# Phase 1 top-k threshold search split between the Scalar and Vector engines, with a correction of the key and the mask finish moved to GpSimd

A Trainium2 kernel in raw Bass, reviewed for correctness before it was run.

## The reference

~~~python
import jax, jax.numpy as jnp
from jax import lax
import numpy as np
D_MODEL = 1024
BATCH = 1
SEQ = 1024
DEPTH = 1
HEAD_DIM = 64
N_HEADS = D_MODEL // HEAD_DIM
N_SB_HEADS = N_HEADS // 2
N_DSA_HEADS = N_HEADS - N_SB_HEADS
SB_WIDTH = N_SB_HEADS * HEAD_DIM
DSA_WIDTH = N_DSA_HEADS * HEAD_DIM
MIX_WIDTH = SB_WIDTH + DSA_WIDTH
KV_LORA = D_MODEL // 4
N_IDX_HEADS = 4
IDX_DIM = 64
TOPK_MAX = 256
Q_BLOCK = 128
D_FF = -(-8 * D_MODEL // (3 * 256)) * 256
RMS_EPS = 1e-6
IN_SIZES = (SB_WIDTH, SB_WIDTH, SB_WIDTH,
            DSA_WIDTH, KV_LORA,
            N_IDX_HEADS * IDX_DIM, IDX_DIM,
            N_IDX_HEADS)
IN_COLS = sum(IN_SIZES)
kernel_name = "hybrid_stickbreak_dsa_adaln_block"
def _rmsnorm(x, gain):
    xf = x.astype(jnp.float32)
    y = xf * lax.rsqrt(jnp.mean(xf * xf, axis=-1, keepdims=True) + RMS_EPS)
    return (y * gain.astype(jnp.float32)).astype(x.dtype)
def _modulate(h, shift, scale):
    return h * (1.0 + scale[:, None, :]) + shift[:, None, :]
def _alibi_slopes(n):
    return 2.0 ** (-8.0 * jnp.arange(1, n + 1, dtype=jnp.float32) / n)
def _stick_breaking_attention(q, k, v):
    B, S, H, dh = q.shape
    scale = dh ** -0.5
    outs = []
    for i in range(S // Q_BLOCK):
        q0, end = i * Q_BLOCK, (i + 1) * Q_BLOCK
        z = jnp.einsum('bthd,bshd->bhts', q[:, q0:end], k[:, :end]).astype(jnp.float32) * scale
        t_pos = q0 + jnp.arange(Q_BLOCK)[:, None]
        s_pos = jnp.arange(end)[None, :]
        causal = s_pos < t_pos
        log_1m_beta = jnp.where(causal, jax.nn.log_sigmoid(-z), 0.0)
        tail = lax.cumsum(log_1m_beta, axis=3, reverse=True) - log_1m_beta
        A = jnp.where(causal, jnp.exp(jax.nn.log_sigmoid(z) + tail), 0.0)
        outs.append(jnp.einsum('bhts,bshd->bthd', A.astype(v.dtype), v[:, :end]))
    return jnp.concatenate(outs, axis=1)
def _dsa_attention(q, k, v, q_idx, k_idx, w_idx, slopes, topk):
    B, S, H, dh = q.shape
    scale = dh ** -0.5
    idx_q_scale = IDX_DIM ** -0.5
    idx_w_scale = N_IDX_HEADS ** -0.5
    b_idx = jnp.arange(B)[:, None, None]
    s_pos = jnp.arange(S)
    def block(i):
        q0 = i * Q_BLOCK
        qb = lax.dynamic_slice_in_dim(q, q0, Q_BLOCK, axis=1)
        qib = lax.dynamic_slice_in_dim(q_idx, q0, Q_BLOCK, axis=1)
        wib = lax.dynamic_slice_in_dim(w_idx, q0, Q_BLOCK, axis=1)
        t_pos = q0 + jnp.arange(Q_BLOCK)
        causal = s_pos[None, :] <= t_pos[:, None]
        idx_logits = jnp.einsum('bthd,bsd->btsh', qib, k_idx).astype(jnp.float32) * idx_q_scale
        score = jnp.einsum('btsh,bth->bts', jax.nn.relu(idx_logits),
                           wib.astype(jnp.float32) * idx_w_scale)
        score = jnp.where(causal[None], score, -jnp.inf)
        _, sel = lax.top_k(score, topk)
        k_sel = k[b_idx, sel]
        v_sel = v[b_idx, sel]
        valid = sel <= t_pos[None, :, None]
        dist = (t_pos[None, :, None] - sel).astype(jnp.float32)
        logits = jnp.einsum('bthd,btkd->bhtk', qb, k_sel).astype(jnp.float32) * scale
        logits = logits - slopes[None, :, None, None] * dist[:, None]
        logits = jnp.where(valid[:, None], logits, -jnp.inf)
        p = jax.nn.softmax(logits, axis=-1)
        return jnp.einsum('bhtk,btkd->bthd', p.astype(v.dtype), v_sel)
    out = lax.map(block, jnp.arange(S // Q_BLOCK))
    return jnp.moveaxis(out, 0, 1).reshape(B, S, H, dh)
def _hybrid_mixer(h, w_in, kv_gain, w_uk, w_uv, sb_out_gain, dsa_out_gain, w_o, slopes, topk):
    B, S, _ = h.shape
    proj = h @ w_in
    sb_q, sb_k, sb_v, dsa_q, kv_lat, idx_q, idx_k, idx_w = jnp.split(
        proj, np.cumsum(IN_SIZES)[:-1], axis=-1)
    sb_heads = lambda t: t.reshape(B, S, N_SB_HEADS, HEAD_DIM)
    o_sb = _stick_breaking_attention(sb_heads(sb_q), sb_heads(sb_k), sb_heads(sb_v))
    kv = _rmsnorm(kv_lat, kv_gain)
    k_d = kv @ w_uk
    v_d = kv @ w_uv
    o_dsa = _dsa_attention(dsa_q.reshape(B, S, N_DSA_HEADS, HEAD_DIM), k_d, v_d,
                           idx_q.reshape(B, S, N_IDX_HEADS, IDX_DIM), idx_k, idx_w,
                           slopes, topk)
    o = jnp.concatenate([_rmsnorm(o_sb.reshape(B, S, SB_WIDTH), sb_out_gain),
                         _rmsnorm(o_dsa.reshape(B, S, DSA_WIDTH), dsa_out_gain)], axis=-1)
    return o @ w_o
def _swiglu(h, w_gate, w_up, w_down):
    return (jax.nn.silu(h @ w_gate) * (h @ w_up)) @ w_down
def setup_inputs(seed: int = 0) -> dict:
    key = jax.random.key(seed)
    ks = jax.random.split(key, 20)
    nrm = lambda k, shape, s: jax.random.normal(k, shape, jnp.float32) * s
    gain = lambda k, shape: 1.0 + nrm(k, shape, 0.02)
    L, D = DEPTH, D_MODEL
    return {
        "x": nrm(ks[0], (BATCH, SEQ, D), 1.0),
        "c": nrm(ks[1], (BATCH, D), 1.0),
        "w_mod": nrm(ks[2], (L, D, 6 * D), 0.5 * D ** -0.5),
        "b_mod": nrm(ks[3], (L, 6 * D), 0.02),
        "norm1_gain": gain(ks[4], (L, D)),
        "norm2_gain": gain(ks[5], (L, D)),
        "w_in": nrm(ks[6], (L, D, IN_COLS), D ** -0.5),
        "kv_gain": gain(ks[7], (L, KV_LORA)),
        "w_uk": nrm(ks[8], (L, KV_LORA, HEAD_DIM), KV_LORA ** -0.5),
        "w_uv": nrm(ks[9], (L, KV_LORA, HEAD_DIM), KV_LORA ** -0.5),
        "sb_out_gain": gain(ks[10], (L, SB_WIDTH)),
        "dsa_out_gain": gain(ks[11], (L, DSA_WIDTH)),
        "w_o": nrm(ks[12], (L, MIX_WIDTH, D), MIX_WIDTH ** -0.5),
        "w_gate": nrm(ks[13], (L, D, D_FF), D ** -0.5),
        "w_up": nrm(ks[14], (L, D, D_FF), D ** -0.5),
        "w_down": nrm(ks[15], (L, D_FF, D), D_FF ** -0.5),
        "w_mod_final": nrm(ks[16], (D, 2 * D), 0.5 * D ** -0.5),
        "b_mod_final": nrm(ks[17], (2 * D,), 0.02),
        "final_gain": gain(ks[18], (D,)),
    }
def reference(x, c, w_mod, b_mod, norm1_gain, norm2_gain, w_in, kv_gain, w_uk, w_uv,
              sb_out_gain, dsa_out_gain, w_o, w_gate, w_up, w_down,
              w_mod_final, b_mod_final, final_gain):
    S = x.shape[1]
    topk = min(TOPK_MAX, S // 4)
    slopes = _alibi_slopes(N_DSA_HEADS)
    c_act = jax.nn.silu(c)
    for l in range(DEPTH):
        mod = c_act @ w_mod[l] + b_mod[l]
        sh1, sc1, g1, sh2, sc2, g2 = jnp.split(mod, 6, axis=-1)
        h = _modulate(_rmsnorm(x, norm1_gain[l]), sh1, sc1)
        x = x + g1[:, None, :] * _hybrid_mixer(h, w_in[l], kv_gain[l], w_uk[l], w_uv[l],
                                               sb_out_gain[l], dsa_out_gain[l], w_o[l],
                                               slopes, topk)
        h = _modulate(_rmsnorm(x, norm2_gain[l]), sh2, sc2)
        x = x + g2[:, None, :] * _swiglu(h, w_gate[l], w_up[l], w_down[l])
    sh_f, sc_f = jnp.split(c_act @ w_mod_final + b_mod_final, 2, axis=-1)
    return _modulate(_rmsnorm(x, final_gain), sh_f, sc_f)
_drawn_inputs = setup_inputs
def setup_inputs(seed=0):
    import zlib
    import numpy as np
    out = dict(_drawn_inputs(seed))
    spreads = {}
    factors = {'norm2_gain': 8.0,
     'kv_gain': 8.0,
     'sb_out_gain': 23.408,
     'dsa_out_gain': 24.233,
     'final_gain': 8.796,
     'b_mod_final': 2.94}
    for name, (base, spread) in spreads.items():
        noise = np.random.default_rng([zlib.crc32(name.encode()), seed]).standard_normal(out[name].shape)
        drawn = base * np.exp(spread * noise) if base else spread * noise
        out[name] = __import__('jax').numpy.asarray(drawn.astype(out[name].dtype))
    for name, factor in factors.items():
        out[name] = (out[name] * factor).astype(out[name].dtype)
    return out
~~~

## The kernel before

This version passed the check below.

Parts that the change does not touch are left out, as marked.

~~~python
from contextlib import ExitStack
import concourse.bass as bass
from concourse import mybir
F32 = mybir.dt.float32
F32R = mybir.dt.float32r
I32 = mybir.dt.int32
ALU = mybir.AluOpType
ACT = mybir.ActivationFunctionType
AX = mybir.AxisListType
P = 128
SEQ = 1024
D = 1024
NT = SEQ // P
KD = D // P
HD = 64
NH = 8
NPAIR = NH // 2
KV = D // 4
NIH = 4
TOPK = 256
FF = 2816
NM = FF // P
EPS = 1e-6
BIG = 1e30
HALF = SEQ // 2
ZCLAMP = 40.0
C_SBQ, C_SBK, C_SBV, C_DQ, C_LAT = 0, 512, 1024, 1536, 2048
C_IQ = C_LAT + KV
C_IK = C_IQ + NIH * HD
IKW = HD + NIH
R_BMOD, R_N1, R_N2, R_KV, R_SBG, R_DG, R_C = 0, 48, 56, 64, 66, 70, 74
NROWS = R_C + KD
def soff(i):
    return P * (i * (i + 1) // 2)
class Kit:
    def __init__(self, nc):
        self.nc, self.used = nc, []
    def sem(self, name):
        self.used.append(self.nc.alloc_semaphore(name=name))
        return self.used[-1]
    def release(self):
        self.nc.clear_and_free_semaphores(self.used)
        self.nc.all_engine_barrier()
        self.used = []
    def sems(self, name, n):
        return [self.sem(f"{name}{i}") for i in range(n)]
def sbuf(nc, ctx, name, shape, dt=F32):
    return ctx.enter_context(nc.sbuf_tensor(name, shape, dt))
def psum(nc, ctx, name, shape, dt=F32):
    return ctx.enter_context(nc.psum_tensor(name, shape, dt))
def phase0(nc, k, g, A):
    with ExitStack() as ctx:
# ... lines 53 to 92 left out
        with nc.Block() as block:
# ... lines 94 to 107 left out
            def _(pool):
# ... lines 109 to 119 left out
                pool.tensor_copy(g.tneg[:], g.tneg_f[:]).then_inc(const_ready, 1)
                pool.tensor_copy(g.dist[:], g.dist_i[:]).then_inc(const_ready, 1)
                pool.tensor_scalar(g.bigid[:], g.ident[:], BIG, None, ALU.mult).then_inc(const_ready, 1)
                pool.tensor_scalar(g.nneg[:], g.ones[:], -1.0, None, ALU.mult).then_inc(const_ready, 1)
                for j in range(2):
                    pool.wait_ge(ssd, 4 * j + 4)
# ... lines 126 to 130 left out
            def _(act):
                act.wait_ge(cols_ready, 1)
                act.activation(g.csil[:], g.cols[:, R_C:R_C + KD], ACT.Silu).then_inc(csil_ready, 1)
                def square(i):
                    act.wait_ge(x_loaded[i], 16)
                    if i >= 2:
                        act.wait_ge(ssd, i - 1)
                    act.activation(junk[:, i % 2], xt[:, i, :], ACT.Square, accum_out=ss[:, i:i + 1]).then_inc(ssd, 1)
                def normalise(i):
                    act.wait_ge(rs, i // 4 + 1)
                    act.activation(xt[:, i, :], xt[:, i, :], ACT.Copy, scale=rstd[:, i:i + 1]).then_inc(xh, 1)
                def modulate(n):
                    t = n % KD
# ... lines 144 to 147 left out
                    act.activation(hf[:, n % 2], ps_t[:, n % 4], ACT.Identity,
                                   bias=g.b1[:, t:t + 1], scale=g.a1[:, t:t + 1]).then_inc(hfs, 1)
                for i in range(4):
                    square(i)
# ... lines 152 to 185 left out
            def _(dve):
# ... lines 187 to 192 left out
                dve.wait_ge(vecT, 1)
                dve.tensor_copy(g.cols[:, 0:NROWS], ps_v[:, 0:NROWS]).then_inc(cols_ready, 1)
                dve.wait_ge(csil_ready, 1)
                for j in range(4):
                    dve.wait_ge(wm_loaded[j % 2], 16 * (j // 2 + 1))
                    dve.tensor_scalar(acc[:, j], wm[:, j % 2, 0], g.csil[:, 0:1], None, ALU.mult).then_inc(chain, 1)
                    for t in range(1, KD):
                        dve.wait_ge(chain, 7 * j + t)
                        dve.scalar_tensor_tensor(out=acc[:, j], in0=wm[:, j % 2, t], scalar=g.csil[:, t:t + 1],
                                                 in1=acc[:, j], op0=ALU.mult, op1=ALU.add)\
                           .then_inc(chain if t < KD - 1 else accd, 1)
                dve.wait_ge(modm, 4)
                dve.tensor_tensor(mb[:], ps_m[:, 0:16], g.cols[:, 0:16], ALU.add).then_inc(mbs, 1)
                dve.wait_ge(mbs, 1)
                dve.tensor_copy(g.b1[:], mb[:, 0:8]).then_inc(ab, 1)
# ... lines 208 to 225 left out
def phase1(nc, k, g, A, scr):
    with ExitStack() as ctx:
        raw = sbuf(nc, ctx, "win_raw", [P, 2, KD, P])
        wh = sbuf(nc, ctx, "win_hi", [P, 2, KD, P], F32R)
        wl = sbuf(nc, ctx, "win_lo", [P, 2, KD, P], F32R)
        evf = sbuf(nc, ctx, "proj_full", [P, 2, SEQ])
        evh = sbuf(nc, ctx, "proj_hi", [P, 2, SEQ], F32R)
        evl = sbuf(nc, ctx, "proj_lo", [P, 2, SEQ], F32R)
        rl = sbuf(nc, ctx, "relu", [P, 2, SEQ])
        junk = sbuf(nc, ctx, "cmp_junk", [P, soff(NT)], mybir.dt.uint8)
        lath = sbuf(nc, ctx, "lat_hi", [P, 2, SEQ], F32R)
        latl = sbuf(nc, ctx, "lat_lo", [P, 2, SEQ], F32R)
        wkr = sbuf(nc, ctx, "wukv_raw", [P, 2, P])
        wks = sbuf(nc, ctx, "wukv", [P, 2, P])
        wkh = sbuf(nc, ctx, "wukv_hi", [P, 2, P], F32R)
        wkl = sbuf(nc, ctx, "wukv_lo", [P, 2, P], F32R)
        ssv = sbuf(nc, ctx, "kv_ssv", [P, NT])
        cnt = sbuf(nc, ctx, "cnt", [P, 8])
        need = sbuf(nc, ctx, "need", [P, 8])
        key = sbuf(nc, ctx, "key", [P, 8], I32)
        bit = sbuf(nc, ctx, "bit", [P, 8], I32)
        cand = sbuf(nc, ctx, "cand", [P, 8], I32)
        sg = sbuf(nc, ctx, "sg", [P, 8], I32)
        thr = sbuf(nc, ctx, "thr", [P, 8], I32)
        keep = sbuf(nc, ctx, "keep", [P, 8], I32)
        with ExitStack() as c:
            qis = sbuf(nc, c, "qidx_stack", [P, NIH, SEQ], F32R)
            kih = sbuf(nc, c, "kidx_hi2", [P, SEQ], F32R)
            kil = sbuf(nc, c, "kidx_lo2", [P, SEQ], F32R)
        with ExitStack() as c:
            gt = sbuf(nc, c, "gt", [P, SEQ])
            eq = sbuf(nc, c, "eq", [P, SEQ])
            cum = sbuf(nc, c, "cum", [P, SEQ])
        ps_p = psum(nc, ctx, "ps_proj", [P, 2, SEQ])
        ps_s = psum(nc, ctx, "ps_score", [P, 2, SEQ])
        raw_loaded = k.sems("win_loaded", 2)
        whi = k.sem("win_hi_ready")
        wlo = k.sem("win_lo_ready")
        proj = k.sem("proj_done")
        full = k.sem("proj_full_ready")
        hi = k.sem("proj_hi_ready")
        lo = k.sem("proj_lo_ready")
        spill = k.sems("proj_spilled", 2)
        wtr = k.sem("idxw_transposed")
        wtk = k.sem("idxw_ready")
        sqr = k.sem("lat_squared")
        zs = k.sem("idx_logits")
        rel = k.sem("idx_relu")
        scd = k.sem("score_summed")
        dgm = k.sem("diag_masked")
        kvw = k.sem("wukv_loaded")
        kvs = k.sem("wukv_scaled")
        kvh = k.sem("wukv_hi_ready")
        kvl = k.sem("wukv_lo_ready")
        ssm = k.sem("lat_ss_summed")
        ssn = k.sem("lat_ss_scaled")
        rkv = k.sem("lat_rstd_ready")
        kvp = k.sem("kv_projected")
        kvt = k.sem("kv_tok_ready")
        vdh = k.sem("vd_hi_ready")
        vdl = k.sem("vd_lo_ready")
        ktr = k.sem("kd_transposed")
        kfl = k.sem("kd_full_ready")
        kdh = k.sem("kd_hi_ready")
        kdl = k.sem("kd_lo_ready")
        kdup = k.sem("kd_doubled")
        tk = k.sem("topk_chain")
        sl = k.sem("select_chain")
        m01 = k.sem("first_blocks")
        w_in = A["w_in"][0].rearrange("(t p) n -> p t n", p=P)
        fixed = (C_IQ, C_IQ + P, C_IK, C_LAT, C_LAT + P)
        T_IKW, T_LAT, N1, NL = 2, 3, 5, 16
        units = [(i, h) for i in range(2, NT) for h in range(NIH)]
        base_spill = (128, 64)
        width = lambda n: IKW if n == T_IKW else P
        with nc.Block() as block:
            @block.sync
            def _(sp):
                def load(i, n):
                    if n >= 2:
                        sp.wait_ge(wlo, i + (n - 1))
                    c = fixed[n] if n < N1 else P * (n - N1)
                    src = w_in[:, :, bass.ds(i * P + c, P)] if n >= N1 else w_in[:, :, c:c + width(n)]
                    sp.dma_start(raw[:, n % 2, :, 0:width(n)], src).then_inc(raw_loaded[n % 2], 16)
                def stack_q(n):
                    for part, ready, top in ((evh, hi, 0), (evl, lo, HD)):
                        sp.wait_ge(ready, n + 1)
                        for j in range(2):
# ... lines 314 to 346 left out
                for s in range(2):
                    sp.wait_ge(spill[s], base_spill[s] + 16 * NL)
            @block.scalar
            def _(act):
                def w_hi(i, n):
# ... lines 352 to 355 left out
                    act.activation(wh[:, n % 2, :, 0:w], raw[:, n % 2, :, 0:w], ACT.Copy).then_inc(whi, 1)
                def evac(i, n, scale):
                    m = width(n)
                    act.wait_ge(proj, i + (n + 1))
                    if n >= 2:
                        act.wait_ge(lo, i + (n - 1))
                    act.activation(evf[0:m, n % 2], ps_p[0:m, n % 2], ACT.Copy, scale=scale).then_inc(full, 1)
                def e_hi(i, n, dst=None, spills=0):
                    m = width(n)
                    act.wait_ge(full, i + (n + 1))
                    if n >= N1 or spills:
                        act.wait_ge(spill[n % 2], i * 16 + spills)
                    act.activation(evh[0:m, n % 2] if dst is None else dst, evf[0:m, n % 2], ACT.Copy).then_inc(hi, 1)
                w_hi(0, 0)
                w_hi(0, 1)
# ... lines 371 to 375 left out
                act.activation(g.wtok[:], ps_s[:, 0, 0:NIH * NT].rearrange("p (a b) -> p a b", b=NIH),
                               ACT.Copy, scale=0.5).then_inc(wtk, 1)
                act.wait_ge(kvw, 32)
                for t in range(2):
                    act.activation(wks[:, t], wkr[:, t], ACT.Copy, scale=g.cols[:, R_KV + t:R_KV + t + 1]).then_inc(kvs, 1)
                act.wait_ge(kvs, 2)
                act.activation(wkh[:], wks[:], ACT.Copy).then_inc(kvh, 1)
# ... lines 383 to 393 left out
                e_hi(0, T_LAT + 1, dst=lath[:, 1])
                for t in range(2):
                    act.wait_ge(scd, len(units) - 1 + t)
                    act.activation(rl[:, t], evf[:, (T_LAT + t) % 2], ACT.Square).then_inc(sqr, 1)
                act.wait_ge(ssm, 1)
                act.activation(ssv[:], ps_s[:, 0, 0:NT], ACT.Copy, scale=1.0 / KV).then_inc(ssn, 1)
                act.wait_ge(kvp, 1)
                act.wait_ge(rkv, 1)
                for i in range(NT):
                    act.activation(rl[:, 0, P * i:P * i + P], ps_s[:, 1, P * i:P * i + P], ACT.Copy,
                                   scale=g.rkv[:, i:i + 1]).then_inc(kvt, 1)
                act.wait_ge(kvt, NT)
                act.activation(g.vd[:, :, 0:HD], rl[:, 0].rearrange("p (b d) -> p b d", b=NT)[:, :, HD:P],
                               ACT.Copy).then_inc(vdh, 1)
                act.wait_ge(ktr, 1)
                act.activation(rl[0:HD, 1], ps_s[0:HD, 0], ACT.Copy).then_inc(kfl, 1)
                for top in (0, HD):
                    act.activation(g.kdh[top:top + HD], ps_s[0:HD, 0], ACT.Copy).then_inc(kdh, 1)
                def step(i, j):
                    evac(i, N1 + j, g.qscale[:, bass.ds(i + j, 1)])
                    e_hi(i, N1 + j, spills=base_spill[(N1 + j) % 2])
                with act.Fori(0, NL - 2, 2) as i:
                    for j in range(2):
                        w_hi(i, N1 + 2 + j)
                        step(i, j)
                for j in range(2):
                    step(NL - 2, j)
            @block.gpsimd
            def _(pool):
                def w_lo(i, n):
                    w = width(n)
                    pool.wait_ge(whi, i + (n + 1))
                    if n >= 2:
                        pool.wait_ge(proj, i + (n - 1))
                    pool.tensor_tensor(wl[:, n % 2, :, 0:w], raw[:, n % 2, :, 0:w],
                                       wh[:, n % 2, :, 0:w].bitcast(F32), ALU.subtract).then_inc(wlo, 1)
                def e_lo(i, n, dst=None, high=None, spills=0):
                    m = width(n)
                    pool.wait_ge(hi, i + (n + 1))
                    if n >= N1 or spills:
                        pool.wait_ge(spill[n % 2], i * 16 + spills)
                    pool.tensor_tensor(evl[0:m, n % 2] if dst is None else dst, evf[0:m, n % 2],
                                       (evh[0:m, n % 2] if high is None else high).bitcast(F32),
                                       ALU.subtract).then_inc(lo, 1)
                w_lo(0, 0)
                w_lo(0, 1)
                for n in range(3):
                    w_lo(0, n + 2)
# ... lines 442 to 446 left out
                for i in range(2):
                    s = g.score[:, soff(i):soff(i + 1)]
                    pool.tensor_copy(s, g.dist[:, SEQ - P * (i + 1):SEQ]).then_inc(m01, 1)
                for i in range(NT):
                    if i < 2:
# ... lines 452 to 454 left out
                    s = g.score[:, soff(i + 1) - P:soff(i + 1)]
                    pool.affine_select(out=s, in_=s, compare_op=ALU.is_ge, fill=-BIG if i < 2 else -3e38,
                                       base=0, pattern=[[-1, P]], channel_multiplier=1).then_inc(dgm, 1)
                w_lo(0, 6)
                e_lo(0, T_LAT + 1, dst=latl[:, 1], high=lath[:, 1])
                pool.wait_ge(ssn, 1)
                pool.tensor_scalar(ssv[:], ssv[:], 1.0, EPS, ALU.mult, ALU.add).then_inc(ssn, 1)
                pool.wait_ge(ssn, 2)
                pool.tensor_tensor(g.rkv[:], ssv[:], g.nhalf[:], ALU.pow).then_inc(rkv, 1)
                pool.wait_ge(vdh, 1)
                pool.tensor_tensor(g.vd[:, :, HD:P], rl[:, 0].rearrange("p (b d) -> p b d", b=NT)[:, :, HD:P],
                                   g.vd[:, :, 0:HD].bitcast(F32), ALU.subtract).then_inc(vdl, 1)
                pool.wait_ge(kfl, 1)
                pool.wait_ge(kdh, 1)
                pool.tensor_tensor(g.kdl[0:HD], rl[0:HD, 1], g.kdh[0:HD].bitcast(F32), ALU.subtract).then_inc(kdl, 1)
                with pool.Fori(0, NL - 2, 2) as i:
                    for j in range(2):
                        w_lo(i, N1 + 2 + j)
                        e_lo(i, N1 + j, spills=base_spill[(N1 + j) % 2])
                for j in range(2):
                    e_lo(NL - 2, N1 + j, spills=base_spill[(N1 + j) % 2])
            @block.tensor
            def _(pe):
                def project(i, n):
                    pe.wait_ge(wlo, i + (n + 1))
                    if n >= 2:
                        pe.wait_ge(full, i + (n - 1))
                    s, m = n % 2, width(n)
                    tile_products(pe, ps_p[0:m, s], wh[:, s, :, 0:m], wl[:, s, :, 0:m], g.hTh, g.hTl).then_inc(proj, 1)
                for n in range(3):
                    project(0, n)
                pe.wait_ge(full, T_IKW + 1)
                for i in range(NT):
                    last = pe.transpose(ps_s[:, 0, NIH * i:NIH * i + NIH], evf[HD:IKW, 0, P * i:P * i + P],
                                        g.ident[HD:IKW, HD:IKW])
                last.then_inc(wtr, 1)
                project(0, T_LAT)
                pe.wait_ge(wtk, 1)
                pe.wait_ge(spill[0], 128)
                pe.wait_ge(spill[1], 64)
                for u, (i, h) in enumerate(units):
                    if u >= 2:
                        pe.wait_ge(rel, u - 1)
# ... lines 498 to 520 left out
                pe.wait_ge(kvt, NT)
                for i in range(NT):
                    last = pe.transpose(ps_s[:, 0, P * i:P * i + P], rl[:, 0, P * i:P * i + P], g.ident[:])
                last.then_inc(ktr, 1)
                with pe.Fori(0, NL, 2) as i:
                    for j in range(2):
                        project(i, N1 + j)
            @block.vector
            def _(dve):
                for u, (i, h) in enumerate(units):
                    w = P * (i + 1)
                    s = g.score[:, soff(i):soff(i + 1)]
                    dve.wait_ge(rel, u + 1)
                    if h == 0:
                        dve.tensor_scalar(s, rl[:, u % 2, 0:w], g.wtok[:, i, 0:1], None, ALU.mult).then_inc(scd, 1)
                    else:
                        dve.wait_ge(scd, u)
                        dve.scalar_tensor_tensor(out=s, in0=rl[:, u % 2, 0:w], scalar=g.wtok[:, i, h:h + 1], in1=s,
                                                 op0=ALU.mult, op1=ALU.add).then_inc(scd, 1)
                dve.memset(bit[:], 1 << 30).then_inc(tk, 1)
                dve.wait_ge(dgm, NT)
                def counts(at, done):
                    for i in range(2, NT):
                        w = slice(soff(i), soff(i + 1))
                        last = dve.tensor_scalar(junk[:, w], g.score[:, w], at(i - 2), None, ALU.is_ge, ALU.add,
                                                 accum_out=cnt[:, i - 2:i - 1])
                    last.then_inc(done, 1)
                NB = NT - 2
                b = slice(0, NB)
                counts(lambda i: 0.0, tk)
                dve.wait_ge(tk, 2)
                dve.tensor_scalar(key[:, b], cnt[:, b], float(TOPK), -2.0 ** 31, ALU.is_lt, ALU.mult).then_inc(tk, 1)
                with dve.Fori(0, 31) as n:
                    dve.wait_ge(tk, n * 8 + 3)
                    dve.tensor_tensor(cand[:, b], key[:, b], bit[:, b], ALU.bitwise_or).then_inc(tk, 1)
                    dve.wait_ge(tk, n * 8 + 4)
                    dve.tensor_scalar(sg[:, b], cand[:, b], 31, 0x7FFFFFFF, ALU.arith_shift_right,
                                      ALU.bitwise_and).then_inc(tk, 1)
                    dve.wait_ge(tk, n * 8 + 5)
                    dve.tensor_tensor(thr[:, b], cand[:, b], sg[:, b], ALU.bitwise_xor).then_inc(tk, 1)
                    dve.wait_ge(tk, n * 8 + 6)
                    counts(lambda i: thr[:, i:i + 1].bitcast(F32), tk)
                    dve.wait_ge(tk, n * 8 + 7)
                    dve.tensor_scalar(keep[:, b], cnt[:, b], float(TOPK), -1.0, ALU.is_ge, ALU.mult).then_inc(tk, 1)
                    dve.wait_ge(tk, n * 8 + 8)
                    dve.tensor_tensor(keep[:, b], keep[:, b], bit[:, b], ALU.bitwise_and).then_inc(tk, 1)
                    dve.wait_ge(tk, n * 8 + 9)
                    dve.tensor_tensor(key[:, b], key[:, b], keep[:, b], ALU.bitwise_or).then_inc(tk, 1)
                    dve.tensor_scalar(bit[:, b], bit[:, b], 1, None, ALU.logical_shift_right).then_inc(tk, 1)
                dve.wait_ge(tk, 31 * 8 + 3)
                dve.tensor_scalar(sg[:, b], key[:, b], 31, 0x7FFFFFFF, ALU.arith_shift_right,
                                  ALU.bitwise_and).then_inc(tk, 1)
                dve.wait_ge(tk, 31 * 8 + 4)
                dve.tensor_tensor(thr[:, b], key[:, b], sg[:, b], ALU.bitwise_xor).then_inc(tk, 1)
                dve.wait_ge(tk, 31 * 8 + 5)
                done = [0]
                def then(ins):
                    ins.then_inc(sl, 1)
                    done[0] += 1
                    dve.wait_ge(sl, done[0])
                for i in range(2, NT):
                    w = P * (i + 1)
                    s = g.score[:, soff(i):soff(i + 1)]
                    t = thr[:, i - 2:i - 1].bitcast(F32)
                    o = slice(i - 2, i - 1)
                    dve.tensor_scalar(gt[:, 0:w], s, t, None, ALU.is_gt, ALU.add, accum_out=cnt[:, o])
                    then(dve.tensor_scalar(eq[:, 0:w], s, t, None, ALU.is_equal))
                    dve.tensor_scalar(need[:, o], cnt[:, o], -1.0, float(TOPK), ALU.mult, ALU.add)
                    then(dve.tensor_tensor_scan(cum[:, 0:w], eq[:, 0:w], eq[:, 0:w], 0.0, ALU.add, ALU.max))
                    then(dve.scalar_tensor_tensor(out=eq[:, 0:w], in0=cum[:, 0:w], scalar=need[:, o],
                                                  in1=eq[:, 0:w], op0=ALU.is_le, op1=ALU.mult))
                    then(dve.tensor_tensor(gt[:, 0:w], gt[:, 0:w], eq[:, 0:w], ALU.add))
                    then(dve.tensor_scalar(gt[:, 0:w], gt[:, 0:w], -1.0, BIG, ALU.add, ALU.mult))
                    then(dve.tensor_tensor(s, gt[:, 0:w], g.dist[:, SEQ - w:SEQ], ALU.add))
def phase2(nc, k, g, scr):
    GRP = [[(G, b) for b in range(4 * G + 3, -1, -1)] for G in range(2)]
    HU = sum(len(x) for x in GRP)
    NU = 2 * HU
    units = [(j, G, b) for j in range(2) for grp in GRP for G, b in grp]
    off = lambda G, b: P * max(0, b - 4 * G)
    first = {}
    n = 0
    for G in range(2):
        for b in range(4 * G + 4):
            first[G, b] = n - off(G, b)
            n += HALF - off(G, b)
    diag = [b >= 4 * G for j, G, b in units]
    ZS = 5
    with ExitStack() as ctx:
        qh = sbuf(nc, ctx, "sb_q_hi2", [P, 2, SEQ], F32R)
        ql = sbuf(nc, ctx, "sb_q_lo2", [P, 2, SEQ], F32R)
        ks = sbuf(nc, ctx, "sb_k_stack", [P, 2, SEQ], F32R)
        vt = sbuf(nc, ctx, "sb_vT_stack", [P, 2, SEQ])
        vs = sbuf(nc, ctx, "sb_v", [P, 2, NT, P], F32R)
        ph = sbuf(nc, ctx, "sp_hi", [P, n], F32R)
# ... lines 616 to 641 left out
        od = k.sem("o_stored")
        def at(u):
            return 0 <= u < NU
        def sl(u):
            j, G, b = units[u]
            return slice(off(G, b), HALF)
# ... lines 648 to 652 left out
        with nc.Block() as block:
            @block.sync
            def _(sp):
                scr2 = scr.rearrange("t x p n -> (t x p) n")
                def load(i, ahead, j):
                    for dst, t0, parts in ((qh, 0, (0, 0)), (ql, 0, (1, 1)), (ks, 4, (0, 1)), (vt, 8, (0, 1))):
                        for x in range(2):
                            d = dst[HD * x:HD * x + HD, j]
                            r = (2 * t0 + ahead + parts[x]) * P + HD * j
                            src = scr2[r:r + HD, :] if i is None else scr2[bass.ds(i * P + r, HD), :]
                            sp.dma_start(d if dst is vt else d.bitcast(F32), src).then_inc(loaded[j], 16)
                load(None, 0, 0)
                load(None, 0, 1)
# ... lines 666 to 670 left out
            def _(act):
                act.sem_inc(ar, ZS)
                act.preload_act_table_set("natural_log_exp_and_others")
                with act.Fori(0, NH // 2) as it:
                    def step(s):
# ... lines 676 to 682 left out
                        if at(u):
                            act.wait_ge(cl, it * NU + (u + 1))
                            act.activation(e[:, u % 2, sl(u)], e[:, u % 2, sl(u)], ACT.Exp).then_inc(ex, 1)
                        u = s - 3
                        if at(u):
                            act.wait_ge(cum, it * NU + (u + 6))
                            act.wait_ge(alr, it * NU + (u + 1))
                            act.activation(a[:, u % 2, sl(u)], z[:, u % ZS, sl(u)], ACT.Exp).then_inc(ar, 1)
                        u = s
                        if at(u):
                            act.wait_ge(ex, it * NU + (u + 1))
                            act.activation(e[:, u % 2, sl(u)], e[:, u % 2, sl(u)], ACT.Ln, bias=1.0).then_inc(ln, 1)
                        u = s - 6
                        if at(u) and group_end(u):
# ... lines 697 to 720 left out
            def _(dve):
                dve.sem_inc(mx, 2)
                dve.sem_inc(od, 2)
                with dve.Fori(0, NH // 2) as it:
                    for s in range(-1, NU + 7):
                        u = s - 4
                        if at(u):
                            dve.wait_ge(ar, it * NU + (u + 1 + ZS))
                            dve.wait_ge(vd, it * NU + (u + 1))
                            dve.tensor_copy(ah[:, u % 2, sl(u)], a[:, u % 2, sl(u)]).then_inc(ahr, 1)
                        u = s - 1
                        if at(u):
# ... lines 733 to 737 left out
                            dve.wait_ge(cum, it * NU + (u + 1))
                            dve.tensor_copy(ph[:, psl(u)], sp_[:, u % 2, sl(u)]).then_inc(phr, 1)
                        u = s + 1
                        if at(u):
                            dve.wait_ge(z_rdy, it * NU + (u + 1))
                            dve.wait_ge(mx, it * NU + (u + 1))
                            dve.tensor_scalar(e[:, u % 2, sl(u)], z[:, u % ZS, sl(u)], ZCLAMP, None, ALU.min).then_inc(cl, 1)
                        u = s - 6
                        if at(u) and group_end(u):
# ... lines 747 to 805 left out
def phase3(nc, k, g, A, scr, vecs):
# ... lines 807 to 813 left out
    NU, NC = len(units), len(chunks)
    last_chunk = [max(q for q in range(NC) if chunks[q][0] == u) for u in range(NU)]
    TS = 4
    with ExitStack() as ctx:
# ... lines 818 to 866 left out
        STEPS = NH // 2
        NPOOL = len(mods) - NH
        def of(u):
            return [q for q in range(NC) if chunks[q][0] == u]
        with nc.Block() as block:
# ... lines 872 to 912 left out
            def _(pool):
                for c in range(NPOOL):
                    pool.wait_ge(wm_loaded[c % 2], 16 * (c // 2 + 1))
                    pool.tensor_scalar(acc[:, c], wm[:, c % 2, 0], g.csil[:, 0:1], None, ALU.mult).then_inc(chain, 1)
                    for t in range(1, KD):
                        n = 7 * c + t - 1
# ... lines 919 to 932 left out
            def _(act):
                act.sem_inc(ex, 2)
                with act.Fori(0, NH // 2) as it:
                    for s in range(NU + 3):
                        if s < NU:
                            j, i = units[s]
                            w = P * (i + 1)
                            act.wait_ge(tt, it * NU + (s + 3))
                            act.wait_ge(td, it * NC + (last_chunk[s - 2] + 2 if s >= 2 else 1))
                            act.activation(pe_[:, s % 2, 0:w], nl[:, s % 2, 0:w], ACT.Exp, scale=-1.0,
                                           bias=nm[:, s % 2:s % 2 + 1], accum_out=sm[:, s % 4:s % 4 + 1]).then_inc(ex, 1)
                        for q in of(s - 1):
                            w = P * chunks[q][4]
                            act.wait_ge(td, it * NC + (q + 2))
                            act.wait_ge(vd, it * NC + (q + 1))
                            act.activation(th[:, q % TS, 0:w], tr[:, q % 2, 0:w], ACT.Copy).then_inc(thr, 1)
                        u = s - 3
                        if u >= 0:
# ... lines 951 to 953 left out
                            act.activation(tmp[:, u % 2], o[:, u % 2, HD:P], ACT.Copy,
                                           scale=rs[:, u % 4:u % 4 + 1]).then_inc(f1, 1)
            @block.vector
            def _(dve):
# ... lines 958 to 960 left out
                with dve.Fori(0, NH // 2) as it:
# ... lines 962 to 965 left out
                    for s in range(-1, NU + 3):
# ... lines 967 to 976 left out
                        for q in of(s - 1):
                            w = P * chunks[q][4]
                            dve.wait_ge(thr, it * NC + (q + 1))
                            dve.tensor_tensor(tl[:, q % TS, 0:w], tr[:, q % 2, 0:w], th[:, q % TS, 0:w].bitcast(F32),
                                              ALU.subtract).then_inc(tlr, 1)
# ... lines 982 to 993 left out
                        if 0 <= s < NU:
# ... lines 995 to 999 left out
                            else:
                                dve.wait_ge(accp, it * (2 * KD - 2) + (KD - 1) * c + t)
                                ins = dve.scalar_tensor_tensor(out=x, in0=wm[:, 2 + c, t], scalar=g.csil[:, t:t + 1],
                                                               in1=x, op0=ALU.mult, op1=ALU.add)
                            ins.then_inc(accp if t < KD - 1 else accv, 1)
                dve.wait_ge(colm, 1)
                dve.tensor_tensor(mb[:], z[:, 0, 0:16], g.cols[:, 24:40], ALU.add).then_inc(mbs, 1)
                dve.wait_ge(mbs, 1)
                dve.tensor_copy(g.b2[:], mb[:, 0:8]).then_inc(mbs, 1)
# ... lines 1009 to 1071 left out
def phase4(nc, k, g, A, vecs):
    NF = 2 * KD
    with ExitStack() as ctx:
# ... lines 1075 to 1116 left out
        with nc.Block() as block:
# ... lines 1118 to 1126 left out
            def _(act):
# ... lines 1128 to 1132 left out
                for i in range(NT):
                    if i >= 2:
                        act.wait_ge(dss, i - 1)
                    act.activation(hf[:, i % 2], g.otok[:, i], ACT.Square, accum_out=ss[:, i:i + 1]).then_inc(dss, 1)
                for n in range(4):
                    square_sb(n)
# ... lines 1139 to 1145 left out
                for i in range(NT):
                    act.wait_ge(drs, 1)
                    act.activation(g.otok[:, i], g.otok[:, i], ACT.Copy, scale=ss[:, i:i + 1]).then_inc(dsc, 1)
                    if i % 2:
                        w_hi(2 + i // 2)
                for h in range(2):
                    for f in range(4):
# ... lines 1153 to 1156 left out
                        act.activation(hf[:, n % 2], ps_t[:, f % 2], ACT.Copy,
                                       scale=g.cols[:, R_DG + f:R_DG + f + 1]).then_inc(hfd, 1)
                    if h == 0:
                        for t in range(6, KD):
                            w_hi(t)
                for i in range(NT):
# ... lines 1163 to 1165 left out
                    act.activation(g.otok[:, 0:2], g.x1[:, i].rearrange("p (a n) -> p a n", a=2), ACT.Square,
                                   accum_out=g.ss2[:, i:i + 1]).then_inc(s2, 1)
            @block.gpsimd
            def _(pool):
# ... lines 1170 to 1226 left out
            def _(dve):
# ... lines 1228 to 1241 left out
                for h in range(2):
                    dve.wait_ge(srs, 1)
                    for b in range(4):
                        n = 4 * h + b
                        if n >= 2:
                            dve.wait_ge(spr, n - 1)
                        dve.tensor_scalar(sq[:, b % 2, 0:P], g.ident[:], rc[:, n:n + 1], None, ALU.mult).then_inc(dgr, 1)
                    dve.wait_ge(spr, 4 * h + 4)
                    if h == 1:
# ... lines 1251 to 1280 left out
def phase5(nc, k, g, A, vecs, out):
    MC = 2
    NCH = NM // MC
    UN = 2 * MC
    half = lambda h: slice(HALF * h, HALF * h + HALF)
    with ExitStack() as ctx:
# ... lines 1287 to 1341 left out
        ND = 2 * NT
        with nc.Block() as block:
            @block.sync
            def _(sp):
# ... lines 1346 to 1367 left out
                for i in range(NT):
                    sp.wait_ge(op if i % 2 else od, i // 2 + 1)
                    sp.dma_start(ob[i], g.x1[:, i]).then_inc(stored, 16)
                sp.wait_ge(stored, 16 * NT)
            @block.scalar
            def _(act):
# ... lines 1374 to 1377 left out
                def gate(it, u):
                    act.wait_ge(gu, it * UN + (u + 1 + 4))
                    act.wait_ge(gat, it * UN + (u + 1))
                    act.activation(sg[:, u % 2], ps_g[:, u % 2], ACT.Silu).then_inc(sil, 1)
                def d_hi(it):
                    act.wait_ge(dsc, it + 1)
# ... lines 1384 to 1386 left out
                for h in range(2):
                    for b in range(4):
                        i = 4 * h + b
                        if h == 1:
                            act.wait_ge(tr, KD)
                        act.activation(xh[:, b], g.x1[:, i], ACT.Copy, scale=rstd[:, i:i + 1]).then_inc(xhr, 1)
                    for t in range(KD):
                        n = KD * h + t
# ... lines 1395 to 1397 left out
                        act.activation(sg[:, n % 2], ps_d[:, n % 4], ACT.Identity, bias=g.b2[:, t:t + 1],
                                       scale=g.a2[:, t:t + 1]).then_inc(hfr, 1)
                        if n in (2, 4):
                            w_hi(0, n // 2 - 1)
# ... lines 1402 to 1487 left out
            def _(dve):
# ... lines 1489 to 1533 left out
                LAG = 2
# ... lines 1535 to 1542 left out
def emit(nc, A, out, upto=9):
    with ExitStack() as ctx:
        k = Kit(nc)
        scr = nc.dram_tensor("scr_qkv", [16, 2, P, SEQ], F32, kind="Internal").ap()
        vecs = nc.dram_tensor("scr_vectors", [4, D], F32, kind="Internal").ap()
# ... lines 1548 to 1556 left out
        with ExitStack() as co:
            with ExitStack() as c03:
# ... lines 1559 to 1582 left out
                g.osb = co.enter_context(nc.sbuf_tensor("o_sbT", [P, NPAIR, SEQ], F32, side="right"))
                g.otok = co.enter_context(nc.sbuf_tensor("o_dtok", [P, NT, NH * HD], F32, side="right"))
# ... lines 1585 to 1595 left out
_INS = ["x", "c", "w_mod", "b_mod", "norm1_gain", "norm2_gain", "w_in", "kv_gain", "w_uk", "w_uv", "sb_out_gain",
        "dsa_out_gain", "w_o", "w_gate", "w_up", "w_down", "w_mod_final", "b_mod_final", "final_gain"]
_OUTS = [((1, SEQ, D), "float32")]
def kernel(**inputs):
# ... lines 1600 to 1605 left out
    for name in _INS:
        a = _np.ascontiguousarray(inputs[name])
        arrays[f"in_{name}_dram"] = a
        args[name] = nc.dram_tensor(f"in_{name}_dram", a.shape, _mybir.dt.from_np(a.dtype), kind="ExternalInput").ap()
    out = nc.dram_tensor("out_0_dram", _OUTS[0][0], _mybir.dt.float32, kind="ExternalOutput").ap()
# ... lines 1611 to 1614 left out
~~~

## The change

The bitwise threshold search of the sparse-attention selection runs 31 rounds of counting, and all of the counting sat on the Vector engine. The change gives four of the six score blocks to the Scalar engine. It sums `Sign(thr - score)` there, interleaved with the projection loop it already runs, while the Vector engine counts the two widest blocks. A single count after the search adds one to a key when the sign sum fell one step short. GpSimd turns the selection into the additive mask, double-buffered against the Vector engine.

~~~diff
--- before.py
+++ after.py
@@ -27,8 +27,9 @@
 C_SBQ, C_SBK, C_SBV, C_DQ, C_LAT = 0, 512, 1024, 1536, 2048
 C_IQ = C_LAT + KV
 C_IK = C_IQ + NIH * HD
 IKW = HD + NIH
+NACT = 4
 R_BMOD, R_N1, R_N2, R_KV, R_SBG, R_DG, R_C = 0, 48, 56, 64, 66, 70, 74
 NROWS = R_C + KD
 def soff(i):
     return P * (i * (i + 1) // 2)
@@ -246,15 +247,18 @@
         bit = sbuf(nc, ctx, "bit", [P, 8], I32)
         cand = sbuf(nc, ctx, "cand", [P, 8], I32)
         sg = sbuf(nc, ctx, "sg", [P, 8], I32)
         thr = sbuf(nc, ctx, "thr", [P, 8], I32)
-        keep = sbuf(nc, ctx, "keep", [P, 8], I32)
+        keep = sbuf(nc, ctx, "keep", [P, 8])
+        kbit = sbuf(nc, ctx, "kept_bit", [P, 8], I32)
+        half16 = sbuf(nc, ctx, "key_halves", [P, 3, 8], I32)
+        lim = sbuf(nc, ctx, "cnt_limit", [P, 8])
         with ExitStack() as c:
             qis = sbuf(nc, c, "qidx_stack", [P, NIH, SEQ], F32R)
             kih = sbuf(nc, c, "kidx_hi2", [P, SEQ], F32R)
             kil = sbuf(nc, c, "kidx_lo2", [P, SEQ], F32R)
         with ExitStack() as c:
-            gt = sbuf(nc, c, "gt", [P, SEQ])
+            gt = sbuf(nc, c, "gt", [P, 2, SEQ])
             eq = sbuf(nc, c, "eq", [P, SEQ])
             cum = sbuf(nc, c, "cum", [P, SEQ])
         ps_p = psum(nc, ctx, "ps_proj", [P, 2, SEQ])
         ps_s = psum(nc, ctx, "ps_score", [P, 2, SEQ])
@@ -288,8 +292,13 @@
         kfl = k.sem("kd_full_ready")
         kdh = k.sem("kd_hi_ready")
         kdl = k.sem("kd_lo_ready")
         kdup = k.sem("kd_doubled")
+        cb = k.sem("signs_summed")
+        lims = k.sem("limits_set")
+        selr = k.sem("selection_ready")
+        selb = k.sem("selection_scaled")
+        seld = k.sem("distances_placed")
         tk = k.sem("topk_chain")
         sl = k.sem("select_chain")
         m01 = k.sem("first_blocks")
         w_in = A["w_in"][0].rearrange("(t p) n -> p t n", p=P)
@@ -411,13 +420,25 @@
                     act.activation(g.kdh[top:top + HD], ps_s[0:HD, 0], ACT.Copy).then_inc(kdh, 1)
                 def step(i, j):
                     evac(i, N1 + j, g.qscale[:, bass.ds(i + j, 1)])
                     e_hi(i, N1 + j, spills=base_spill[(N1 + j) % 2])
+                def count(first):
+                    act.wait_ge(tk, first + 6)
+                    for c in range(NACT):
+                        w = slice(soff(c + 2), soff(c + 3))
+                        last = act.activation(junk[:, w].bitcast(mybir.dt.int8), g.score[:, w], ACT.Sign, scale=-1.0,
+                                              bias=thr[:, c:c + 1].bitcast(F32), accum_out=cnt[:, c:c + 1])
+                    last.then_inc(cb, 1)
                 with act.Fori(0, NL - 2, 2) as i:
                     for j in range(2):
+                        for b in range(3):
+                            count(i * (3 * 8) + (3 * j + b) * 8)
                         w_hi(i, N1 + 2 + j)
                         step(i, j)
                 for j in range(2):
+                    if j == 0:
+                        for b in range(3 * (NL - 2), 31):
+                            count(8 * b)
                     step(NL - 2, j)
             @block.gpsimd
             def _(pool):
                 def w_lo(i, n):
@@ -472,8 +493,16 @@
                         w_lo(i, N1 + 2 + j)
                         e_lo(i, N1 + j, spills=base_spill[(N1 + j) % 2])
                 for j in range(2):
                     e_lo(NL - 2, N1 + j, spills=base_spill[(N1 + j) % 2])
+                for n, i in enumerate(range(NT - 1, 1, -1)):
+                    w = P * (i + 1)
+                    x = gt[:, n % 2, 0:w]
+                    pool.wait_ge(selr, n + 1)
+                    pool.tensor_scalar(x, x, -1.0, BIG, ALU.add, ALU.mult).then_inc(selb, 1)
+                    pool.wait_ge(selb, n + 1)
+                    pool.tensor_tensor(g.score[:, soff(i):soff(i + 1)], x, g.dist[:, SEQ - w:SEQ], ALU.add)\
+                        .then_inc(seld, 1)
             @block.tensor
             def _(pe):
                 def project(i, n):
                     pe.wait_ge(wlo, i + (n + 1))
@@ -538,18 +567,22 @@
                         dve.scalar_tensor_tensor(out=s, in0=rl[:, u % 2, 0:w], scalar=g.wtok[:, i, h:h + 1], in1=s,
                                                  op0=ALU.mult, op1=ALU.add).then_inc(scd, 1)
                 dve.memset(bit[:], 1 << 30).then_inc(tk, 1)
                 dve.wait_ge(dgm, NT)
-                def counts(at, done):
-                    for i in range(2, NT):
+                def counts(at, done, op=ALU.is_ge, cols=range(NT - 2)):
+                    for i in (c + 2 for c in cols):
                         w = slice(soff(i), soff(i + 1))
-                        last = dve.tensor_scalar(junk[:, w], g.score[:, w], at(i - 2), None, ALU.is_ge, ALU.add,
+                        last = dve.tensor_scalar(junk[:, w], g.score[:, w], at(i - 2), None, op, ALU.add,
                                                  accum_out=cnt[:, i - 2:i - 1])
                     last.then_inc(done, 1)
                 NB = NT - 2
                 b = slice(0, NB)
+                for c in range(NB):
+                    n = P * (c + 3)
+                    dve.memset(lim[:, c:c + 1], float(n - 2 * TOPK if c < NACT else n - TOPK)).then_inc(lims, 1)
                 counts(lambda i: 0.0, tk)
                 dve.wait_ge(tk, 2)
+                dve.wait_ge(lims, NB)
                 dve.tensor_scalar(key[:, b], cnt[:, b], float(TOPK), -2.0 ** 31, ALU.is_lt, ALU.mult).then_inc(tk, 1)
                 with dve.Fori(0, 31) as n:
                     dve.wait_ge(tk, n * 8 + 3)
                     dve.tensor_tensor(cand[:, b], key[:, b], bit[:, b], ALU.bitwise_or).then_inc(tk, 1)
@@ -558,41 +591,62 @@
                                       ALU.bitwise_and).then_inc(tk, 1)
                     dve.wait_ge(tk, n * 8 + 5)
                     dve.tensor_tensor(thr[:, b], cand[:, b], sg[:, b], ALU.bitwise_xor).then_inc(tk, 1)
                     dve.wait_ge(tk, n * 8 + 6)
-                    counts(lambda i: thr[:, i:i + 1].bitcast(F32), tk)
+                    counts(lambda i: thr[:, i:i + 1].bitcast(F32), tk, ALU.is_lt, range(NACT, NB))
                     dve.wait_ge(tk, n * 8 + 7)
-                    dve.tensor_scalar(keep[:, b], cnt[:, b], float(TOPK), -1.0, ALU.is_ge, ALU.mult).then_inc(tk, 1)
+                    dve.wait_ge(cb, n + 1)
+                    dve.tensor_tensor(keep[:, b], cnt[:, b], lim[:, b], ALU.is_le).then_inc(tk, 1)
                     dve.wait_ge(tk, n * 8 + 8)
-                    dve.tensor_tensor(keep[:, b], keep[:, b], bit[:, b], ALU.bitwise_and).then_inc(tk, 1)
+                    dve.tensor_tensor(kbit[:, b], keep[:, b], bit[:, b], ALU.mult).then_inc(tk, 1)
                     dve.wait_ge(tk, n * 8 + 9)
-                    dve.tensor_tensor(key[:, b], key[:, b], keep[:, b], ALU.bitwise_or).then_inc(tk, 1)
+                    dve.tensor_tensor(key[:, b], key[:, b], kbit[:, b], ALU.bitwise_or).then_inc(tk, 1)
                     dve.tensor_scalar(bit[:, b], bit[:, b], 1, None, ALU.logical_shift_right).then_inc(tk, 1)
                 dve.wait_ge(tk, 31 * 8 + 3)
-                dve.tensor_scalar(sg[:, b], key[:, b], 31, 0x7FFFFFFF, ALU.arith_shift_right,
-                                  ALU.bitwise_and).then_inc(tk, 1)
-                dve.wait_ge(tk, 31 * 8 + 4)
-                dve.tensor_tensor(thr[:, b], key[:, b], sg[:, b], ALU.bitwise_xor).then_inc(tk, 1)
-                dve.wait_ge(tk, 31 * 8 + 5)
                 done = [0]
                 def then(ins):
                     ins.then_inc(sl, 1)
                     done[0] += 1
                     dve.wait_ge(sl, done[0])
-                for i in range(2, NT):
+                def threshold():
+                    then(dve.tensor_scalar(sg[:, b], key[:, b], 31, 0x7FFFFFFF, ALU.arith_shift_right,
+                                           ALU.bitwise_and))
+                    then(dve.tensor_tensor(thr[:, b], key[:, b], sg[:, b], ALU.bitwise_xor))
+                threshold()
+                a = slice(0, NACT)
+                low, high, carry = (half16[:, x, a] for x in range(3))
+                counts(lambda i: thr[:, i:i + 1].bitcast(F32), sl, ALU.is_gt, range(NACT))
+                done[0] += 1
+                dve.wait_ge(sl, done[0])
+                then(dve.tensor_scalar(kbit[:, a], cnt[:, a], float(TOPK), None, ALU.is_ge))
+                then(dve.tensor_scalar(low, key[:, a], 0xFFFF, None, ALU.bitwise_and))
+                then(dve.tensor_tensor(low, low, kbit[:, a], ALU.add))
+                then(dve.tensor_scalar(carry, low, 16, None, ALU.logical_shift_right))
+                then(dve.tensor_scalar(high, key[:, a], 16, None, ALU.arith_shift_right))
+                then(dve.tensor_tensor(high, high, carry, ALU.add))
+                then(dve.tensor_scalar(high, high, 16, None, ALU.logical_shift_left))
+                then(dve.tensor_scalar(low, low, 0xFFFF, None, ALU.bitwise_and))
+                then(dve.tensor_tensor(key[:, a], high, low, ALU.bitwise_or))
+                threshold()
+                then(dve.tensor_scalar(sg[:, b], thr[:, b], 0x7F800000, None, ALU.bitwise_and))
+                then(dve.tensor_scalar(sg[:, b], sg[:, b], 0, -1, ALU.is_gt, ALU.mult))
+                then(dve.tensor_tensor(thr[:, b], thr[:, b], sg[:, b], ALU.bitwise_and))
+                for n, i in enumerate(range(NT - 1, 1, -1)):
                     w = P * (i + 1)
+                    x = gt[:, n % 2, 0:w]
                     s = g.score[:, soff(i):soff(i + 1)]
                     t = thr[:, i - 2:i - 1].bitcast(F32)
                     o = slice(i - 2, i - 1)
-                    dve.tensor_scalar(gt[:, 0:w], s, t, None, ALU.is_gt, ALU.add, accum_out=cnt[:, o])
+                    if n >= 2:
+                        dve.wait_ge(seld, n - 1)
+                    dve.tensor_scalar(x, s, t, None, ALU.is_gt, ALU.add, accum_out=cnt[:, o])
                     then(dve.tensor_scalar(eq[:, 0:w], s, t, None, ALU.is_equal))
                     dve.tensor_scalar(need[:, o], cnt[:, o], -1.0, float(TOPK), ALU.mult, ALU.add)
                     then(dve.tensor_tensor_scan(cum[:, 0:w], eq[:, 0:w], eq[:, 0:w], 0.0, ALU.add, ALU.max))
                     then(dve.scalar_tensor_tensor(out=eq[:, 0:w], in0=cum[:, 0:w], scalar=need[:, o],
                                                   in1=eq[:, 0:w], op0=ALU.is_le, op1=ALU.mult))
-                    then(dve.tensor_tensor(gt[:, 0:w], gt[:, 0:w], eq[:, 0:w], ALU.add))
-                    then(dve.tensor_scalar(gt[:, 0:w], gt[:, 0:w], -1.0, BIG, ALU.add, ALU.mult))
-                    then(dve.tensor_tensor(s, gt[:, 0:w], g.dist[:, SEQ - w:SEQ], ALU.add))
+                    dve.tensor_tensor(x, x, eq[:, 0:w], ALU.add).then_inc(selr, 1)
+                    dve.wait_ge(selr, n + 1)
 def phase2(nc, k, g, scr):
     GRP = [[(G, b) for b in range(4 * G + 3, -1, -1)] for G in range(2)]
     HU = sum(len(x) for x in GRP)
     NU = 2 * HU
~~~

## The check

The check is the build for the chip, then a run in the instruction-level simulator with its race detector on. The run must end, and the outputs must be finite and agree with the reference within bounds. The ways it can end:

A. it passes
B. a data race: two accesses to the same memory (SBUF, PSUM or DRAM) that nothing orders, a PSUM bank conflict among them
C. a semaphore race: a wait that different increments can meet, or an increment or clear that is not ordered with a wait and can change what the wait sees
D. deadlock or hang: instructions wait on each other for ever, whether the build finds the cycle, the simulator stops, or the run times out
E. NaN or inf turns up in an output or on the way
F. wrong values: finite, but they differ from the reference by more than the check allows
G. a read of memory that was never written or still holds another tile's data, or an access out of bounds
H. the build refuses the kernel: no space, an operand or instruction that the hardware rules do not allow, or a check of the builder such as low-precision accumulation
I. the chip stops the program with an error

## The review, before the run

**Rounds on the Scalar engine against rounds on the Vector engine (least trusted).** The Vector engine runs `with dve.Fori(0, 31) as n`.
- `tk` is 3 on entry: the memset, the zero count and the first key. Each trip adds 8, so it ends at 30*8 + 11 = 251.
- The old version added two more increments after the loop. The new `threshold()` increments `sl` instead, so 251 is final, and no other engine raises `tk`.

The Scalar engine calls `count(i * (3 * 8) + (3 * j + b) * 8)` with `b` in `range(3)`, inside `act.Fori(0, NL - 2, 2)` and `for j in range(2)`.
- `NL` is 16, so `i` takes 0, 2, ..., 12: seven trips of two steps of three counts, which is 42 rounds.
- The round number is 3(i + j) + b and runs from 0 to 41, but only 0 to 30 exist.
- The tail `range(3 * (NL - 2), 31)` is `range(42, 31)`, which is empty. The tail can only add missing rounds and cannot remove surplus ones.
- Two rounds per step would give 28 in the loop and three in the tail.

At i=10, j=0, b=0 the round is 30. It waits for 246, which is reached.
At b=1 the wait is 240 + 8 + 6 = 254 against a final 251, so the Scalar engine never passes it.

The rest then stops:
- `w_hi` for tile 12 is never issued, so GpSimd waits on `whi` in `w_lo`.
- The Tensor engine waits on `wlo` for tile 12, and the sync queue's later loads and spills starve.
- GpSimd never reaches its new mask loop, so `seld` stays 0. The Vector engine stops in the selection at n=2 on `dve.wait_ge(seld, n - 1)`.

No line closes this suspicion.

**Could something fail earlier?**
- `cnt`: the Scalar engine writes columns 0–3 after `tk` reaches 8n+6. The Vector engine reads them after `dve.wait_ge(cb, n + 1)`. The next write waits for the following round's `thr`, which comes after `keep`. Ordered.
- `thr`: rewritten only after the `cb` wait, when the Scalar engine has finished reading it. Ordered.
- `junk`: the two engines take disjoint blocks in the loop. The initial and final counts are ordered by `tk` and `cb`.
- `g.score`: the Scalar engine's reads follow `dve.wait_ge(dgm, NT)` through `tk`. GpSimd's overwrites follow `selr`.
- `gt`: two slots, reused behind `seld >= n - 1`. `gt`, `eq` and `cum` need 16 KiB, the same size as the freed `qis`. The Tensor engine finished reading `qis` before the score chain ended.
- `lims`: six increments and a wait for `NB` = 6, so `lim` is written before use.
- `sl`, `selr`, `selb` and `seld` each have one incrementing engine and matching counts. No ambiguous wait found.

**Numerics of the split.** The Trainium skill's "ScalarE: Activation LUTs" gives an activation as func(scale*in + bias), so the sum is (less than) − (greater than).
- Keeping a bit when the sum is at most n−512 means eq + 2·gt ≥ 512.
- With eq=1 and gt=255 the true key fails and the key below it passes. The later `is_gt` count then finds 256 and adds one. Ties with enough equal values stay put.
- The 16-bit split keeps the add below 2^24.
- The Vector blocks use n−256 with `is_lt`, which equals the old test for non-NaN thresholds. Reachable candidates are not NaN with bounded scores and more than 256 valid entries per row.
- `keep * bit` multiplies 0 or 1 by a power of two, which is exact.

**Build.** The new tiles are small. The int8 view of `junk` and the pointer bias look legal. A refusal is a small residual risk.

Chances: A 2%, B 1%, C 1%, D 93%, E 0.3%, F 1%, G 0.4%, H 1%, I 0.3%.

Forecast: D

## The result

The version deadlocked.

~~~text
DeadlockException: Deadlock detected!
simulate(): machine quiescent with 19 timeline(s) still parked — deadlock:
  core 0 I-1435: parked on SemWait { wait: SyncWait { sync_type: semaphore, id: 133, ant_name: Some("win_lo_ready"), wait_mode: sem_ge_reg, wait_value: None, wait_reg: Some("PE_tmp_1431") }, receive_overhead_ns: 12 }
  core 0 I-1727: parked on SemWait { wait: SyncWait { sync_type: semaphore, id: 167, ant_name: Some("distances_placed"), wait_mode: sem_ge_imm, wait_value: Some(1), wait_reg: None }, receive_overhead_ns: 7 }
  core 0 I-1728: parked on DeviceAcquire { device: Engine { engine: DVE, component: WAIT_STAGE }, role: OTHER, parts: DeviceParts { mask: 65535, mode: 0 } }
  core 0 I-1730: parked on DeviceAcquire { device: Engine { engine: DVE, component: WAIT_STAGE }, role: OTHER, parts: DeviceParts { mask: 65535, mode: 0 } }
  core 0 I-1731: parked on DeviceAcquire { device: Engine { engine: DVE, component: WAIT_STAGE }, role: OTHER, parts: DeviceParts { mask: 65535, mode: 0 } }
  core 0 I-1733: parked on DeviceAcquire { device: Engine { engine: DVE, component: WAIT_STAGE }, role: OTHER, parts: DeviceParts { mask: 65535, mode: 0 } }
  core 0 I-1735: parked on DeviceAcquire { device: Engine { engine: DVE, component: WAIT_STAGE }, role: OTHER, parts: DeviceParts { mask: 65535, mode: 0 } }
  core 0 I-1737: parked on DeviceAcquire { device: Engine { engine: DVE, component: WAIT_STAGE }, role: OTHER, parts: DeviceParts { mask: 65535, mode: 0 } }
  core 0 I-6884: parked on SemWait { wait: SyncWait { sync_type: semaphore, id: 136, ant_name: Some("proj_hi_ready"), wait_mode: sem_ge_reg, wait_value: None, wait_reg: Some("SP_tmp_533") }, receive_overhead_ns: 0 }
  core 0 I-751: parked on DeviceAcquire { device: Engine { engine: Activation, component: WAIT_STAGE }, role: OTHER, parts: DeviceParts { mask: 65535, mode: 0 } }
  core 0 I-751: parked on SemWait { wait: SyncWait { sync_type: semaphore, id: 168, ant_name: Some("topk_chain"), wait_mode: sem_ge_reg, wait_value: None, wait_reg: Some("Activation_tmp_748") }, receive_overhead_ns: 8 }
  core 0 I-752: parked on DeviceAcquire { device: Engine { engine: Activation, component: WAIT_STAGE }, role: OTHER, parts: DeviceParts { mask: 65535, mode: 0 } }
  core 0 I-753: parked on DeviceAcquire { device: Engine { engine: Activation, component: WAIT_STAGE }, role: OTHER, parts: DeviceParts { mask: 65535, mode: 0 } }
  core 0 I-754: parked on DeviceAcquire { device: Engine { engine: Activation, component: WAIT_STAGE }, role: OTHER, parts: DeviceParts { mask: 65535, mode: 0 } }
[cut]
~~~

## The repair

A later version passed the same check. Against the failing version:

~~~diff
--- before.py
+++ after.py
@@ -422,28 +422,33 @@
                     evac(i, N1 + j, g.qscale[:, bass.ds(i + j, 1)])
                     e_hi(i, N1 + j, spills=base_spill[(N1 + j) % 2])
                 def count(first):
                     act.wait_ge(tk, first + 6)
                     for c in range(NACT):
                         w = slice(soff(c + 2), soff(c + 3))
                         last = act.activation(junk[:, w].bitcast(mybir.dt.int8), g.score[:, w], ACT.Sign, scale=-1.0,
                                               bias=thr[:, c:c + 1].bitcast(F32), accum_out=cnt[:, c:c + 1])
                     last.then_inc(cb, 1)
-                with act.Fori(0, NL - 2, 2) as i:
+                BT = 3
+                CT = 31 // BT // 2 * 2
+                with act.Fori(0, CT, 2) as i:
                     for j in range(2):
-                        for b in range(3):
-                            count(i * (3 * 8) + (3 * j + b) * 8)
+                        for b in range(BT):
+                            count(i * (BT * 8) + (BT * j + b) * 8)
+                        w_hi(i, N1 + 2 + j)
+                        step(i, j)
+                for b in range(BT * CT, 31):
+                    count(8 * b)
+                with act.Fori(CT, NL - 2, 2) as i:
+                    for j in range(2):
                         w_hi(i, N1 + 2 + j)
                         step(i, j)
                 for j in range(2):
-                    if j == 0:
-                        for b in range(3 * (NL - 2), 31):
-                            count(8 * b)
                     step(NL - 2, j)
             @block.gpsimd
             def _(pool):
                 def w_lo(i, n):
                     w = width(n)
                     pool.wait_ge(whi, i + (n + 1))
                     if n >= 2:
                         pool.wait_ge(proj, i + (n - 1))
                     pool.tensor_tensor(wl[:, n % 2, :, 0:w], raw[:, n % 2, :, 0:w],
~~~

## Which parts matter

Each of these was run through the same check:

- only the part of the repair at lines 431 to 434 (from `with act.Fori(0, NL - 2, 2) as i:`) of the failing version: passed the check
- only the part of the repair at lines 438 to 440 (from `if j == 0:`) of the failing version: deadlocked, as before

## Why

**The fault.** The Scalar engine asks for more search rounds than the Vector engine produces.

The Vector engine runs `with dve.Fori(0, 31) as n`. `tk` is 3 on entry and each trip adds 8, so it stops at 3 + 31 * 8 = 251. After that loop the new code signals through `sl`, and no later line shown raises `tk`.

The Scalar engine's rounds come from these lines:

- `with act.Fori(0, NL - 2, 2) as i:` gives seven trips, since `NL` is 16.
- `for j in range(2):` and `for b in range(3):` give six rounds per trip, so 42 in all, numbered 3(i + j) + b.
- `act.wait_ge(tk, first + 6)` makes round r wait for 8r + 6.

Round 30 falls at i=10, j=0, b=0 and waits for 246, which is reached. Round 31 follows at i=10, j=0, b=1 and waits for 254, which is not. The tail `range(3 * (NL - 2), 31)` is `range(42, 31)`, which is empty, and a tail could not remove surplus rounds anyway.

**How the message comes about.** In Scalar code order, the blocked round stands before `w_hi(10, N1 + 2)` and `step(10, 0)`. The log shows Activation parked on `topk_chain` in register mode, as a wait inside a `Fori` would be.

- GpSimd's loop, where `w_lo` for projection tile 12 needs that `w_hi`, stands before its new mask loop. It therefore never raises `seld`.
- The Tensor engine can project tiles 10 and 11, whose weights were prepared in the trip at i=8. Tile 12 then needs `wlo`, and the log shows `win_lo_ready`.
- The Vector engine has left its 31 rounds and corrected the key. At n=2 it meets `dve.wait_ge(seld, n - 1)`. The log shows `distances_placed` with value 1.

This is not a closed cycle. Round 31 would stay blocked even if the Vector engine ran on, because nothing remaining raises `tk`. The other waits follow from it.

**The repair.** `BT = 3` and `CT = 31 // BT // 2 * 2` give `CT` = 10. The first loop makes five trips and 30 rounds, `for b in range(BT * CT, 31):` adds round 30, and `with act.Fori(CT, NL - 2, 2) as i:` runs the projection steps at i=10 and i=12 without counting.

Round 30 keeps its place just before the `w_hi` of tile 12. Against the failing code, the order changes only by the loss of the eleven rounds 31 to 41. This cures the fault: each of the 31 Vector rounds has one Scalar round, and the outputs then agreed with the reference.

The runs of parts agree. The part at lines 431 to 434 passed alone. The part at lines 438 to 440 still deadlocked alone, because it only deletes the empty tail.

**Not settled.** The log prints no register value, so 254 is computed and not observed. GpSimd does not appear in the 14 of 19 parked entries printed before the cut, so its place is inferred. The sync engine's wait on `proj_hi_ready` fits a starved `step(10, 0)`, but its lines are left out.

## On a chip

The fault would hang a chip too, since the Scalar engine waits for a `topk_chain` value that no instruction produces. This rests on the count in the code and on the Trainium skill's "Debugging Trainium Hangs", which names unsatisfiable semaphore waits as a cause of hangs; a chip run was not run.

## The review in hindsight

The review was right, in letter and in cause. The deciding step was to count both engines' rounds with numbers: "251 is final" for the producer, then "42 rounds" with "only 0 to 30 exist" for the consumer. It found the first wait that fails, "254 against a final 251", and saw that `range(42, 31)` is empty. The tail looked like the balancing term, but it only helps when the loop does too few rounds.

It also followed the blocked wait through `w_hi`, `wlo` and `seld`, and foresaw the Vector engine stopping at n=2. The log shows that stop as `distances_placed` with value 1.

Its remark that two rounds per step would give 28 and three describes a possible repair that is not run. The areas it cleared, such as the `cnt` and `gt` reuse and the numerics of the sign sum, are consistent with the repaired version passing. No real flaw stands out.

## What to carry to other kernels

When work paced by one engine's loop is interleaved into another engine's loop, multiply out both trip counts and compare the largest wait with the semaphore's final value. A tail of the form `range(done, total)` adds missing rounds but is silently empty when the loop has already done too many. In a log with many parked engines, look for the wait that no remaining instruction can meet, because the others may only be its consequences.
